# VectorE main loop: where in the step the low part of a step's projection is split off

A Trainium2 kernel in raw Bass, reviewed for correctness before it was run.

## The reference

~~~python
import math
import jax, jax.numpy as jnp
from jax import lax
import numpy as np
D_MODEL = 1024
BATCH = 1
SEQ = 1024
DEPTH = 1
HEAD_DIM = 64
N_HEADS_A = 8
N_HEADS_B = 4
N_HEADS_MEM = 4
W_A = N_HEADS_A * HEAD_DIM
W_B = N_HEADS_B * HEAD_DIM
W_M = N_HEADS_MEM * HEAD_DIM
MIX_WIDTH = W_A + W_B + W_M
DILATED_PATTERNS = ((128, 1), (512, 4), (2048, 16))
N_IDX_HEADS = 8
IDX_DIM = 64
TOPK_MAX = 256
N_MEM = 256
Q_BLOCK = 128
RMS_EPS = 1e-6
SPLIT_SIZES = (W_A, W_A, W_A, W_B, HEAD_DIM, HEAD_DIM, W_M, MIX_WIDTH,
               N_IDX_HEADS * IDX_DIM, IDX_DIM, N_IDX_HEADS)
IN_COLS = W_A * 3 + W_B + 2 * HEAD_DIM + W_M + MIX_WIDTH + N_IDX_HEADS * IDX_DIM + IDX_DIM + N_IDX_HEADS
kernel_name = "hybrid_dilated_dsa_memory_block"
def rms_norm(x, g):
    x32 = x.astype(jnp.float32)
    y = x32 * lax.rsqrt(jnp.mean(x32 * x32, axis=-1, keepdims=True) + RMS_EPS)
    return (y * g.astype(jnp.float32)).astype(x.dtype)
def alibi_slopes(n):
    return 2.0 ** (-8.0 * jnp.arange(1, n + 1, dtype=jnp.float32) / n)
def dilated_band_attention(q, k, v, slopes, window, dilation):
    B, T, H, Dh = q.shape
    band = window // dilation
    n = T // dilation
    nb = -(-n // band)
    n_pad = nb * band
    def to_sub(a):
        a = a.reshape(B, n, dilation, H, Dh).transpose(0, 2, 3, 1, 4)
        a = jnp.pad(a, ((0, 0), (0, 0), (0, 0), (0, n_pad - n), (0, 0)))
        return a.reshape(B, dilation, H, nb, band, Dh)
    def with_prev(a):
        prev = jnp.pad(a, ((0, 0), (0, 0), (0, 0), (1, 0), (0, 0), (0, 0)))[:, :, :, :-1]
        return jnp.concatenate([prev, a], axis=4)
    qs = to_sub(q)
    kb = with_prev(to_sub(k))
    vb = with_prev(to_sub(v))
    s = jnp.einsum('brhnqc,brhnkc->brhnqk', qs, kb).astype(jnp.float32) * (Dh ** -0.5)
    qi = jnp.arange(band)[:, None]
    ki = jnp.arange(2 * band)[None, :]
    dist = band + qi - ki
    blk = jnp.arange(nb)[:, None, None]
    valid = (dist >= 0) & (dist <= band) & (blk * band + ki - band >= 0)
    bias = -slopes[:, None, None, None] * (dist * dilation).astype(jnp.float32)[None, None]
    s = jnp.where(valid, s + bias, -jnp.inf)
    m = jnp.max(s, axis=-1, keepdims=True)
    p = jnp.exp(s - m)
    l = jnp.sum(p, axis=-1, keepdims=True)
    o = jnp.einsum('brhnqk,brhnkc->brhnqc', p.astype(vb.dtype), vb).astype(jnp.float32) / l
    lse = (m + jnp.log(l))[..., 0]
    o = o.reshape(B, dilation, H, n_pad, Dh)[:, :, :, :n].transpose(0, 3, 1, 2, 4).reshape(B, T, H, Dh)
    lse = lse.reshape(B, dilation, H, n_pad)[..., :n].transpose(0, 3, 1, 2).reshape(B, T, H)
    return o, lse
def dilated_mixture_attention(q, k, v, slopes):
    outs, lses = [], []
    for window, dilation in DILATED_PATTERNS:
        o, lse = dilated_band_attention(q, k, v, slopes, window, dilation)
        outs.append(o)
        lses.append(lse)
    wts = jax.nn.softmax(jnp.stack(lses, axis=0), axis=0)
    return jnp.sum(wts[..., None] * jnp.stack(outs, axis=0), axis=0)
def dsa_attention(qB, kB, vB, qI, kI, wI, slopes):
    B, T, H, Dh = qB.shape
    k_sel = min(TOPK_MAX, T // 4)
    nblk = T // Q_BLOCK
    pos = jnp.arange(T)
    def blocks(a):
        return a.reshape(B, nblk, Q_BLOCK, *a.shape[2:]).swapaxes(0, 1)
    def one_block(args):
        qb, qib, wib, tq = args
        logits = jnp.einsum('bqhc,bsc->bqhs', qib, kI).astype(jnp.float32) * (IDX_DIM ** -0.5)
        score = jnp.einsum('bqh,bqhs->bqs', wib.astype(jnp.float32) * (N_IDX_HEADS ** -0.5),
                           jax.nn.relu(logits))
        causal = pos[None, :] <= tq[:, None]
        score = jnp.where(causal, score, -jnp.inf)
        _, idx = lax.top_k(score, k_sel)
        gather = jax.vmap(lambda kv, ii: kv[ii])
        k_g = gather(kB, idx)
        v_g = gather(vB, idx)
        s = jnp.einsum('bqhc,bqkc->bhqk', qb, k_g).astype(jnp.float32) * (Dh ** -0.5)
        dist = (tq[:, None] - idx).astype(jnp.float32)
        s = s - slopes[None, :, None, None] * dist[:, None]
        admissible = (idx <= tq[:, None])[:, None]
        s = jnp.where(admissible, s, -jnp.inf)
        p = jax.nn.softmax(s, axis=-1)
        return jnp.einsum('bhqk,bqkc->bqhc', p.astype(v_g.dtype), v_g)
    out = lax.map(one_block, (blocks(qB), blocks(qI), blocks(wI), pos.reshape(nblk, Q_BLOCK)))
    return out.swapaxes(0, 1).reshape(B, T, H, Dh)
def memory_attention(q, k, v):
    s = jnp.einsum('bthc,bmhc->bhtm', q, k).astype(jnp.float32) * (q.shape[-1] ** -0.5)
    p = jax.nn.softmax(s, axis=-1)
    return jnp.einsum('bhtm,bmhc->bthc', p.astype(v.dtype), v)
def setup_inputs(seed: int = 0) -> dict:
    key = jax.random.key(seed)
    ks = jax.random.split(key, 8)
    f32 = jnp.float32
    x = jax.random.normal(ks[0], (BATCH, SEQ, D_MODEL), f32)
    mem = jax.random.normal(ks[1], (BATCH, N_MEM, D_MODEL), f32)
    g_in = 1.0 + 0.01 * jax.random.normal(ks[2], (DEPTH, D_MODEL), f32)
    g_mem = 1.0 + 0.01 * jax.random.normal(ks[3], (DEPTH, D_MODEL), f32)
    w_in = jax.random.normal(ks[4], (DEPTH, D_MODEL, IN_COLS), f32) * (D_MODEL ** -0.5)
    w_mem_kv = jax.random.normal(ks[5], (DEPTH, D_MODEL, 2 * W_M), f32) * (D_MODEL ** -0.5)
    w_out = jax.random.normal(ks[6], (DEPTH, MIX_WIDTH, D_MODEL), f32) * (MIX_WIDTH ** -0.5)
    g_final = 1.0 + 0.01 * jax.random.normal(ks[7], (D_MODEL,), f32)
    return {"x": x, "mem": mem, "g_in": g_in, "g_mem": g_mem, "w_in": w_in,
            "w_mem_kv": w_mem_kv, "w_out": w_out, "g_final": g_final}
def reference(x, mem, g_in, g_mem, w_in, w_mem_kv, w_out, g_final):
    B, T, _ = x.shape
    split_points = np.cumsum(np.array(SPLIT_SIZES))[:-1].tolist()
    slopes_a = alibi_slopes(N_HEADS_A)
    slopes_b = alibi_slopes(N_HEADS_B)
    for layer in range(DEPTH):
        h = rms_norm(x, g_in[layer])
        proj = h @ w_in[layer]
        qA, kA, vA, qB, kB, vB, qM, gate, qI, kI, wI = jnp.split(proj, split_points, axis=-1)
        qA = qA.reshape(B, T, N_HEADS_A, HEAD_DIM)
        kA = kA.reshape(B, T, N_HEADS_A, HEAD_DIM)
        vA = vA.reshape(B, T, N_HEADS_A, HEAD_DIM)
        qB = qB.reshape(B, T, N_HEADS_B, HEAD_DIM)
        qM = qM.reshape(B, T, N_HEADS_MEM, HEAD_DIM)
        qI = qI.reshape(B, T, N_IDX_HEADS, IDX_DIM)
        mem_n = rms_norm(mem, g_mem[layer])
        kvM = mem_n @ w_mem_kv[layer]
        kM, vM = jnp.split(kvM, 2, axis=-1)
        kM = kM.reshape(B, -1, N_HEADS_MEM, HEAD_DIM)
        vM = vM.reshape(B, -1, N_HEADS_MEM, HEAD_DIM)
        oA = dilated_mixture_attention(qA, kA, vA, slopes_a)
        oB = dsa_attention(qB, kB, vB, qI, kI, wI, slopes_b)
        oM = memory_attention(qM, kM, vM)
        o = jnp.concatenate([oA.astype(x.dtype).reshape(B, T, W_A),
                             oB.astype(x.dtype).reshape(B, T, W_B),
                             oM.astype(x.dtype).reshape(B, T, W_M)], axis=-1)
        o = o * jax.nn.silu(gate)
        x = x + o @ w_out[layer]
    return rms_norm(x, g_final)
_drawn_inputs = setup_inputs
def setup_inputs(seed=0):
    import zlib
    import numpy as np
    out = dict(_drawn_inputs(seed))
    spreads = {}
    factors = {'g_in': 4.214, 'g_mem': 8.0, 'g_final': 5.722}
    for name, (base, spread) in spreads.items():
        noise = np.random.default_rng([zlib.crc32(name.encode()), seed]).standard_normal(out[name].shape)
        drawn = base * np.exp(spread * noise) if base else spread * noise
        out[name] = __import__('jax').numpy.asarray(drawn.astype(out[name].dtype))
    for name, factor in factors.items():
        out[name] = (out[name] * factor).astype(out[name].dtype)
    return out
~~~

## The kernel before

This version passed the check below.

Parts that the change does not touch are left out, as marked.

~~~python
import math
from contextlib import ExitStack
import numpy as np
import concourse.bass as bass
from concourse import mybir
F32 = mybir.dt.float32
F32R = mybir.dt.float32r
ALU = mybir.AluOpType
ACT = mybir.ActivationFunctionType
AX_X = mybir.AxisListType.X
P = 128
T = 1024
D = 1024
KD = D // P
NT = T // P
N_MEM = 256
MT = N_MEM // P
DH = 64
HALF = 512
H_A, H_B, H_M, H_I = 8, 4, 4, 8
TOPK = 256
FIRST_TOPK = TOPK // P
EPS = 1e-6
BIG = 1e30
C_QA, C_KA, C_VA = 0, 512, 1024
C_QB = 1536
C_KB = C_QB + H_B * DH
C_VB = C_KB + DH
C_QM = C_VB + DH
C_GATE = C_QM + H_M * DH
C_QI = C_GATE + 1024
C_KI = C_QI + H_I * DH
C_WI = C_KI + DH
PAIRS = [("M", 0, 6), ("A", 0, 0), ("A", 1, 1), ("A", 2, 2), ("A", 3, 3), ("B", 0, 4), ("B", 1, 5), ("M", 1, 7)]
NP = len(PAIRS)
STEPS = NP * NT
GATES_WITH = {NP - 3: [NP - 3, NP - 1], NP - 1: []}
# ... lines 38 to 56 left out
W_TILES = w_tiles()
W_OF = {(what, p): n for n, (what, p, _) in enumerate(W_TILES)}
N_W = len(W_TILES)
PRE_W = W_OF["q", 0] + 1
SLOT = {"k": 0, "kvB": 0, "gate": 2, "v": 4, "q": 6}
Q_SLOT = [0] * (NP - 1) + [2]
# ... lines 63 to 66 left out
ENDING = {0: (("gate", NP - 2), 0), 1: (("q", NP - 1), 0), 3: (("gate", NP - 2), 1), 5: (("q", NP - 1), 1)}
LAST_GATE_AT = [(NP - 3, 4), (NP - 3, 5)]
# ... lines 69 to 79 left out
LAST_A = NP - 4
LAST_A_QUERIES = [5, 7]
OPENED = {(LAST_A, 4), (LAST_A, 6), (NP - 2, 4)}
def opens(s):
    return pair_of_step(s) in OPENED
def projection_of_step(s):
    p, i = pair_of_step(s)
    if p == NP - 2:
# ... lines 88 to 91 left out
    for what, at in SLOT.items():
        if (what, p) == ("q", LAST_A):
            continue
        w = W_OF.get((what, p if what == "gate" else p + 1))
        if w is not None and w >= PRE_W and i in (at, at + 1) and (what, p) != ("gate", NP - 1):
            return w, i - at
    if (p, i) in LAST_GATE_AT:
        return W_OF["gate", NP - 1], LAST_GATE_AT.index((p, i))
    return None
def coming(s):
    return min([projection_of_step(q)[0] for q in range(s, STEPS) if projection_of_step(q)], default=N_W)
WO_AT = {STEPS - NT - 6: [0], STEPS - NT - 4: [1, 2], STEPS - NT - 3: [3], STEPS - NT - 2: [4, 5],
         STEPS - NT - 1: [6], STEPS - NT: [7]}
WO_ROOM = [0, 1, 2, 3, 4, 0, 1, 4]
MIXED_ROOM = [3, 2]
OUT_TILES = [4, 5, 6, 7, 0, 1, 2, 3]
OUT_UNITS = [(t, b) for t in OUT_TILES for b in range(2)]
LATE = [4, 5, 6, 7]
FILL_OUT = {STEPS - 8: (None, None, (4, 0)), STEPS: (None, None, (3, 1))}
for _n in range(7):
    FILL_OUT[STEPS - 7 + _n] = (OUT_UNITS[2 * _n + 1], None, OUT_UNITS[2 * _n + 2])
LENT_OUT = [u for u in OUT_UNITS if u[1] == 0]
EARLY_ROWS = [0, 1, 2]
SHARED_ROW = 3
MIDDLE_ROWS = [4, 5]
LAST_ROWS = [6, 7]
MIX_AT = {STEPS - NT - 1: [0], STEPS - NT: [1], STEPS - 7: [2], STEPS - 6: [3],
          STEPS - 5: [4], STEPS - 4: [5], STEPS - 3: [6], STEPS - 2: [7]}
PART_AT = {STEPS - NT - 3: (NP - 2, 0), STEPS - NT: (NP - 2, 1), STEPS - 4: (NP - 1, 0), STEPS: (NP - 1, 1)}
PARTS = list(PART_AT.values())
PART_SLOT = {NP - 2: 6, NP - 1: 4}
# ... lines 123 to 132 left out
def v_turn_of_step(s):
    if s == 0 or projection_of_step(s - 1) is None:
        return None
    w, b = projection_of_step(s - 1)
    return (W_TILES[w][1], b) if W_TILES[w][0] in ("v", "kvB") else None
V_TURNS = [v_turn_of_step(s) for s in range(STEPS) if v_turn_of_step(s)]
def v_turns_before(p, b):
    return V_TURNS.index((p, b))
IDX_TILES = list(range(FIRST_TOPK, NT))
PAIRS_I = H_I // 2
IDX_UNITS = [(i, 2 * j + a) for j in range(PAIRS_I) for a in range(2) for i in IDX_TILES]
PER_PAIR = 2 * len(IDX_TILES)
HELD_UNITS = 2
X_OFF = {i: sum(P * (q + 1) for q in range(FIRST_TOPK, i)) for i in IDX_TILES}
X_COLS = sum(P * (q + 1) for q in IDX_TILES)
K_SLOT = [2, 4]
ROUNDS = TOPK // 8
HALVINGS = 12
NEVER = -3e38
PORTIONS = HALVINGS + 5
REACH_AFTER = 8
# ... lines 154 to 160 left out
def choice_plan():
    stream = [(n, slot) for n in range(len(IDX_TILES)) for slot in range(PORTIONS)]
    portions, settled, reaches, s = {}, {}, {}, 1
    while stream:
        for place, room in enumerate(choice_room(s)):
# ... lines 166 to 168 left out
            while stream and room > 0:
                n, slot = stream.pop(0)
                room -= slot > 0
                portions[s, place].append((n, slot))
                assert slot <= HALVINGS or n - 1 not in settled.values() or s > max(settled)
                if slot == REACH_AFTER and n + 1 < len(IDX_TILES):
                    reaches[s] = n + 1
# ... lines 176 to 179 left out
CHOICE_AT, SETTLED_AT, REACH_AT = choice_plan()
# ... lines 181 to 196 left out
def build_program(nc, x, mem, g_in, g_mem, w_in, w_mem, w_out, g_final, dist_tab, a_tab, out):
    with ExitStack() as ctx:
        def sb(name, shape, dt=F32):
            return ctx.enter_context(nc.sbuf_tensor(name, shape, dt))
        def sem(name):
            return ctx.enter_context(nc.semaphore(name))
# ... lines 203 to 217 left out
        mixed_dram = nc.dram_tensor("mixed_scratch", (NP - 2, P, T), F32, kind="Internal").ap()
# ... lines 219 to 259 left out
        s_ps = [ctx.enter_context(nc.psum_tensor(f"s_ps{a}", [P, T], F32)) for a in range(2)]
        pt_both = ctx.enter_context(nc.psum_tensor("pt_ps", [P, 2, 4, P], F32))
        pt_ps = [pt_both[:, a, :, :] for a in range(2)]
        idx_ps = [s_ps[0][:, :], s_ps[1][:, :], pt_both[:, :, :, :].rearrange("p a b c -> p (a b c)")]
        o_ps = ctx.enter_context(nc.psum_tensor("o_ps", [P, HALF], F32))
        j_ps = ctx.enter_context(nc.psum_tensor("j_ps", [P, HALF], F32))
# ... lines 266 to 359 left out
        n_pre = len(uses)
        steps_of_uses = [s for s in range(STEPS) if projection_of_step(s)]
        uses += [("w", *projection_of_step(s)) for s in steps_of_uses]
        use_number = {u: m for m, u in enumerate(uses)}
        key_uses = [m for m, (kind, w, _) in enumerate(uses) if kind == "w" and W_TILES[w][0] in ("kIwI", "kvB")]
        bank_ids = []
# ... lines 366 to 376 left out
        def out_bank(t, b):
            return s_ps[0][:, HALF:T] if (t, b) in LENT_OUT else j_ps[:, :]
        def is_split(m):
            kind, w, _ = uses[m]
            if kind == "w":
                return W_TILES[w][0] in ("kIwI", "qI", "k", "kvB", "q")
            return kind == "mem" and w < 2
        def splits(m):
            return sum(is_split(q) for q in range(m))
        def free_before(m):
            return max([q + 1 for q in range(m) if bank_ids[q] == bank_ids[m]] + [n_pre if m >= n_pre else 0])
# ... lines 388 to 391 left out
        def projected(w):
            return use_number[("w", w, 1)] + 1
        def raw_of(w):
            return w_raws[w == 1]
        block = ctx.enter_context(nc.Block())
        @block.sync
        def _(sp):
# ... lines 399 to 410 left out
            def load_wm(w):
                if w >= 2:
                    sp.wait_ge(j_done, use_number["mem", w - 2, 0] + 1)
                sp.dma_start(wm_raw[:, w % 2], wm_k[:, :, P * w:P * w + P]).then_inc(wm_in[w % 2], 16)
            sp.dma_start(g_rows[0:KD, :], g_in.rearrange("l (k p) -> (l k) p", p=P)).then_inc(rows_in, 16)
# ... lines 416 to 594 left out
        def _(act):
# ... lines 596 to 718 left out
            for what, n, k in idx_schedule(uses):
# ... lines 720 to 726 left out
                elif k == KD - 1:
                    evacuate(n)
                    if uses[n][0] == "w" and uses[n][2] == 1:
                        split_hi(uses[n][1] + 2)
            m = use_number["w", W_OF["q", 0], 0]
            evacuate(m)
            evacuate(m + 1)
# ... lines 734 to 778 left out
            for s in range(STEPS + 1):
# ... lines 780 to 782 left out
                if s < STEPS:
                    exponent(s, 0)
                if s < STEPS and not wide:
                    exponent(s, 1)
                if s >= 1 and len(chunks(s - 1)) == 2:
# ... lines 788 to 790 left out
                if s < STEPS:
                    if v_turn_of_step(s):
                        keep_values(*v_turn_of_step(s))
                    while next_w < min(coming(s) + 2, N_W):
                        split_hi(next_w)
                        next_w += 1
                    if projection_of_step(s):
                        evacuate(m)
                        m += 1
                    for n in wo_of_step(s):
                        act.wait_ge(wo_in[WO_ROOM[n]], 16 * (len(rooms_before(n)) + 1))
                        act.wait_ge(j_done, use_number["w", N_W - 1, n // 4] + 1)
                        act.activation(wo_chunk(wo_hi, n), wo_raw[WO_ROOM[n]].rearrange("p (b c) -> p b c", b=2),
                                       ACT.Copy).then_inc(wo_hi_ready, 1)
# ... lines 805 to 828 left out
        def _(dve):
# ... lines 830 to 887 left out
                low(v)
            square_sum(7)
            scale_rows(4, 8, 6)
            def split_low(m):
                kind, w, b = uses[m]
                bank = bank_of(m)
                if kind == "mem":
                    dve.wait_ge(j_free, m + 1)
                    dve.scalar_tensor_tensor(out=km[:, w, 1, :], in0=bank[:, 0:N_MEM], scalar=1.0,
                                             in1=km[:, w, 0, :].bitcast(F32), op0=ALU.mult,
                                             op1=ALU.subtract).then_inc(j_split, 1)
                    return
                what, p, _ = W_TILES[w]
                at = first_token(m)
                cut = slice(HALF * b + at, HALF * b + HALF)
                dve.wait_ge(j_free, m + 1)
                def part(dst, rows, hi, scale=1.0):
                    return dve.scalar_tensor_tensor(out=dst, in0=bank[rows, at:], scalar=scale, in1=hi.bitcast(F32),
                                                    op0=ALU.mult, op1=ALU.subtract)
                lower, upper, both = slice(0, DH), slice(DH, P), slice(0, P)
                if what in ("kIwI", "kvB"):
                    part(kk_b[lower, 1, cut], lower, kk_b[lower, 0, cut])
                    last = part(kk_b[upper, 1, cut], lower, kk_b[lower, 0, cut])
                elif what == "k":
                    slot = K_SLOT[p % 2]
                    last = part(qk[both, slot + 1, cut], both, qk[both, slot, cut])
                elif what == "qI":
                    part(q_i[upper, 2 * p, cut], lower, q_i[lower, 2 * p, cut], DH ** -0.5)
                    last = part(q_i[lower, 2 * p + 1, cut], upper, q_i[upper, 2 * p + 1, cut], DH ** -0.5)
                elif PAIRS[p][0] != "B":
                    hi, lo = qk[:, Q_SLOT[p], cut], qk[:, Q_SLOT[p] + 1, cut]
                    last = part(lo, both, hi, query_scale(p, 0))
                else:
                    hi, lo = qk[:, Q_SLOT[p], cut], qk[:, Q_SLOT[p] + 1, cut]
                    part(lo[lower, :], lower, hi[lower, :], query_scale(p, 0))
                    last = part(lo[upper, :], upper, hi[upper, :], query_scale(p, 1))
                last.then_inc(j_split, 1)
            split_low(0)
            for v in range(KD, 2 * KD):
                low(v)
            split_low(1)
            scale_rows(NT, NT + MT, 8)
            split_low(2)
            split_low(3)
            def largest(i):
                dve.tensor_reduce(reach[:, i - FIRST_TOPK:i - FIRST_TOPK + 1], x_slice(i), AX_X, ALU.max,
                                  apply_absolute_value=True).then_inc(reach_ready, 1)
            dve.wait_ge(j_free, use_number[("wturn", 0, 0)] + 1)
            for what, u, k in idx_schedule(uses):
                if what == "fill":
                    if k == KD - 1 and is_split(u):
                        split_low(u)
                    continue
                i, h = IDX_UNITS[u]
                dve.wait_ge(relu_ready, u + 1)
                n = P * (i + 1)
                wt = w_i[:, i, h:h + 1]
                if h == 0:
                    dve.tensor_scalar(x_slice(i), relu[u % 4][:, 0:n], wt, None, ALU.mult).then_inc(idx_added, 1)
                else:
                    dve.wait_ge(idx_added, u - len(IDX_TILES) + 1)
                    dve.scalar_tensor_tensor(out=x_slice(i), in0=relu[u % 4][:, 0:n], scalar=wt, in1=x_slice(i),
                                             op0=ALU.mult, op1=ALU.add).then_inc(idx_added, 1)
            for b in range(2):
                split_low(use_number["w", W_OF["q", 0], b])
            dve.wait_ge(idx_added, len(IDX_UNITS))
            largest(IDX_TILES[0])
            def choose(t, slot):
                xs, n = x_slice(t), P * (t + 1)
                level, step, count, extra, flag, late = (tk[:, c:c + 1] for c in (0, 1, 2, 3, 5, 4))
                some = picked[:, 0:n]
                if slot == 0:
                    dve.wait_ge(idx_masked, t - FIRST_TOPK + 1)
                    link(dve.tensor_scalar(rungs[:, 1, :], rungs[:, 0, :], reach[:, t - FIRST_TOPK:t - FIRST_TOPK + 1],
                                           None, ALU.mult))
                    link(dve.memset(level, 0.0))
                elif slot <= HALVINGS:
                    link(dve.tensor_scalar(unread[:, 0:n], xs, level, None, ALU.is_ge, ALU.add, accum_out=count))
                    link(dve.tensor_scalar(step, count, float(TOPK), rungs[:, 1, slot - 1:slot], ALU.is_ge, ALU.mult))
                    link(dve.tensor_scalar(level, level, rungs[:, 1, slot:slot + 1], step, ALU.subtract, ALU.add))
                elif slot == HALVINGS + 1:
                    if t > FIRST_TOPK:
                        dve.wait_ge(mask_ready, t - FIRST_TOPK)
                    link(dve.tensor_scalar(level, rungs[:, 1, HALVINGS:], -1.01, level, ALU.mult, ALU.add))
                    link(dve.tensor_scalar(some, xs[:, ::-1], level, None, ALU.is_lt, ALU.add, accum_out=count))
                    link(dve.tensor_scalar(extra, count, -1.0, float(n - TOPK), ALU.mult, ALU.add))
                elif slot == HALVINGS + 2:
                    link(dve.scalar_tensor_tensor(out=some, in0=some, scalar=NEVER, in1=xs[:, ::-1],
                                                  op0=ALU.mult, op1=ALU.subtract))
                    link(dve.tensor_scalar(late, extra, 7.5, None, ALU.is_gt))
                    dve.tensor_scalar(flag, extra, -0.5, late, ALU.is_lt, ALU.add).then_inc(spoiled, 1)
                elif slot == HALVINGS + 3:
                    if t == FIRST_TOPK:
                        dve.wait_ge(eight_ready, 1)
                    link(dve.max(cut8[:, 0, :], some))
                    link(dve.scalar_tensor_tensor(out=cut8[:, 0, :], in0=eight[:, :], scalar=extra,
                                                  in1=cut8[:, 0, :], op0=ALU.is_lt, op1=ALU.mult))
                    link(dve.tensor_scalar(cut8[:, 1, :], eight[:, :], extra, NEVER, ALU.is_ge, ALU.mult))
                    link(dve.scalar_tensor_tensor(out=cut8[:, 2, :], in0=cut8[:, 0, :], scalar=1.0, in1=cut8[:, 1, :],
                                                  op0=ALU.mult, op1=ALU.add))
                elif slot == HALVINGS + 4:
                    link(dve.match_replace(out=some, in_to_replace=cut8[:, 2, :], in_values=some, imm_value=NEVER))
            def settle(t):
                xs, n = x_slice(t), P * (t + 1)
                dve.wait_ge(spoiled_any, t - FIRST_TOPK + 1)
                rows = dve.value_load(failed[0:1, 0:1], min_val=0, max_val=P)
                with dve.If(rows > 0):
                    with dve.Fori(0, ROUNDS):
                        dve.max(cut8[:, 0, :], xs)
                        dve.drain()
                        dve.match_replace(out=xs, in_to_replace=cut8[:, 0, :], in_values=xs, imm_value=NEVER)
                        dve.drain()
                    dve.tensor_scalar(picked[:, 0:n], xs[:, ::-1], -2e38, NEVER, ALU.is_ge, ALU.mult)
                dve.drain().then_inc(topk_done, 1)
            def choose_portions(s, place):
                for n, slot in CHOICE_AT.get((s, place), []):
                    choose(IDX_TILES[n], slot)
            def add_bias(s, a):
                p, i = pair_of_step(s)
                g = PAIRS[p][0]
                n = P * key_tiles(s)
                dve.wait_ge(scored[a], s + 1)
                if s >= 2:
                    dve.wait_ge(pt_done[a], CHUNK0[s - 1])
                low_out = nmax[:, a, s % 2:s % 2 + 1]
                dst = prob[:, a, s % 2, 0:n]
                if g == "M":
                    dve.tensor_scalar(dst, s_ps[a][:, 0:n], 1.0, 3e38, ALU.mult, ALU.min,
                                      accum_out=low_out).then_inc(biased[a], 1)
                    return
                if g == "A":
                    if i == 0:
                        dve.wait_ge(bias_in, 32 * p)
                    table, scale = bias[:, a, T - n:T], 1.0
                else:
                    if i == 0:
                        dve.wait_ge(consts_in, 16)
                    if i >= FIRST_TOPK:
                        dve.wait_ge(mask_ready, i - FIRST_TOPK + 1)
                    table, scale = dist_of(i), slope_of(p, a)
                dve.tensor_tensor_reduce(dst, s_ps[a][:, 0:n], table, scale, 3e38, ALU.add, ALU.min,
                                         low_out).then_inc(biased[a], 1)
            def copy_probT(s, c):
                g = CHUNK0[s] + c
                dve.wait_ge(pt_done[1], g + 1)
                if g >= 2:
                    dve.wait_ge(pv_done, g - 1)
                n = len(chunks(s)[c])
                dve.tensor_copy(probT[:, g % 2, 1, 0:n, :], pt_ps[1][:, 0:n, :]).then_inc(pt_ready[1], 1)
            groups = [0]
            def invert_sums(p, g):
                for a in range(2):
                    dve.wait_ge(prob_ready[a], p * NT + 4 * g + 4)
                inverse = lsum[:, p % 2, 4 * g:4 * g + 4, :]
                link(dve.reciprocal(inverse, inverse))
                dve.tensor_copy(linv[:, :, :, :], inverse.unsqueeze(3).broadcast_to([P, 4, 2, DH])).then_inc(linv_ready, 1)
                groups[0] += 1
            def finish_group(p, g):
                dve.wait_ge(gate_ready, sum(w <= W_OF["gate", p] for (what, _), w in W_OF.items() if what == "gate"))
                dve.wait_ge(linv_turned, groups[0])
                cut = slice(HALF * g, HALF * g + HALF)
                dve.tensor_tensor(gates(p)[:, cut], pt_ps[0][:, :, :].rearrange("p a b -> p (a b)"),
                                  gates(p)[:, cut], ALU.mult).then_inc(linv_used, 1)
                dve.wait_ge(linv_used, groups[0])
                dve.wait_ge(pv_done, CHUNK0[p * NT + 4 * g + 4])
                dve.tensor_tensor(gates(p)[:, cut], o_ps[:, :], gates(p)[:, cut], ALU.mult).then_inc(og_ready, 1)
            def add_out(t, b):
                row = y_rows[t][:, HALF * b:HALF * b + HALF]
                dve.wait_ge(out_done, unit_number(t, b) + 1)
                dve.wait_ge(xr_in[t], 16)
                dve.tensor_tensor(row, out_bank(t, b), row, ALU.add).then_inc(y_added, 1)
            def add_last(n):
                row = y_rows[LATE[n]]
                dve.wait_ge(out_done, len(OUT_UNITS) + n + 1)
                dve.wait_ge(y_added, unit_number(LATE[n], 1) + 1)
                dve.tensor_tensor(row, s_ps[n % 2][:, :], row, ALU.add).then_inc(last_added, 1)
            def begin_norm(a, b):
                dve.wait_ge(ysq_ready, b)
                variance(a, b, yvar_ready)
            def end_norm(n, a, b):
                dve.wait_ge(yroot_ready, n + 1)
                inverse_root(a, b)
            def final_norm(t):
                dve.scalar_tensor_tensor(out=y_rows[t], in0=y_rows[t], scalar=stat[:, 3, t:t + 1], in1=gf_row,
                                         op0=ALU.mult, op1=ALU.mult).then_inc(y_final, 1)
            for s in range(STEPS + 1):
                p, i = pair_of_step(s)
                early = FILL_OUT.get(s, (None, None, None))
                wide = s < STEPS and key_tiles(s) > 4
                if s < STEPS:
                    add_bias(s, 0)
                if s < STEPS and not wide:
                    add_bias(s, 1)
                if s >= 1:
                    copy_probT(s - 1, 0)
                if wide:
                    add_bias(s, 1)
                if s >= 1 and (s - 1) % 4 == 3:
                    invert_sums(pair_of_step(s - 1)[0], (s - 1) % NT // 4)
                choose_portions(s, 0)
                if early[0]:
                    add_out(*early[0])
                if s >= 1 and len(chunks(s - 1)) == 2:
                    copy_probT(s - 1, 1)
                if early[1]:
                    add_out(*early[1])
                if s == STEPS:
                    begin_norm(0, len(EARLY_ROWS))
                    end_norm(0, 0, len(EARLY_ROWS))
                if s >= 1 and (s - 1) % 4 == 3:
                    finish_group(pair_of_step(s - 1)[0], (s - 1) % NT // 4)
                if s == STEPS:
                    dve.wait_ge(gf_in, 16)
                    for t in EARLY_ROWS:
                        final_norm(t)
                if early[2]:
                    add_out(*early[2])
                if s < STEPS and projection_of_step(s) and is_split(use_number["w", *projection_of_step(s)]):
                    split_low(use_number["w", *projection_of_step(s)])
                choose_portions(s, 1)
                if s in REACH_AT:
                    largest(IDX_TILES[REACH_AT[s]])
                if s in SETTLED_AT:
                    settle(IDX_TILES[SETTLED_AT[s]])
            for n in range(len(LATE) - 1):
                add_last(n)
            begin_norm(SHARED_ROW, LAST_ROWS[0])
            add_last(len(LATE) - 1)
            end_norm(1, SHARED_ROW, LAST_ROWS[0])
            dve.drain().then_inc(y_inverse, 1)
            final_norm(MIDDLE_ROWS[1])
            begin_norm(LAST_ROWS[0], NT)
            final_norm(MIDDLE_ROWS[0])
            end_norm(2, LAST_ROWS[0], NT)
            for t in LAST_ROWS:
                final_norm(t)
        @block.tensor
        def _(pe):
            pe.wait_ge(ident_ready, 2)
            def turn(v):
                half, k = v // KD, v % KD
                pe.wait_ge(x_ready, (NT // 2 - 1) * (half + 1))
                pe.wait_ge(x_scaled, half + 1)
                if v >= 6:
                    pe.wait_ge(lo_ready, v - 5)
                for c in range(4):
                    last = pe.transpose(turn_banks[v % 6][:, P * c:P * c + P], x_raw[4 * half + c][:, P * k:P * k + P],
                                        ident[:, :])
                last.then_inc(turned, 1)
            def turn_mem(n):
                if n == 0:
                    pe.wait_ge(x_ready, NT - 2 + MT)
                    pe.wait_ge(lo_ready, 2 * KD)
                for a in range(2):
                    for t in range(MT):
                        at = N_MEM * a + P * t
                        k = 2 * n + a
                        last = pe.transpose(turn_banks[n][:, at:at + P], x_raw[NT + t][:, P * k:P * k + P], ident[:, :])
                last.then_inc(mem_turned, 1)
            def fill(m, ks=range(KD)):
                kind, w, b = uses[m]
                bank = bank_of(m)
                if free_before(m) > 0 and ks[0] == 0:
                    wait_evacuated(pe, free_before(m) - 1)
                if kind == "mem":
                    if ks[0] == 0:
                        pe.wait_ge(wm_in[w % 2], 16 * (w // 2 + 1))
                        pe.wait_ge(mem_ready, KD)
                    for k in ks:
                        last = pe.matmul(bank[:, 0:N_MEM], wm_raw[:, w % 2, k, :], memT[:, k, :],
                                         start=(k == 0), stop=(k == KD - 1))
                elif kind == "memturn":
                    pe.wait_ge(j_free, use_number["mem", 3, 0] + 1)
                    for t in range(MT):
                        for f in range(2):
                            at = N_MEM * t + P * f
                            last = pe.transpose(bank[:, at:at + P], vmT[:, f, P * t:P * t + P], ident[:, :])
                elif kind == "wturn":
                    pe.wait_ge(j_free, use_number["w", 0, 1] + 1)
                    for t in range(NT):
                        last = pe.transpose(bank[:, H_I * t:H_I * t + H_I],
                                            w_iT[t // 4][:, P * (t % 4):P * (t % 4) + P], ident[0:H_I, 0:H_I])
                else:
                    if ks[0] == 0:
                        pe.wait_ge(w_lo_ready, w + 1)
                    n = width(w)
                    hi, lo = w_hl[:, w % 2, 0], w_hl[:, w % 2, 1]
                    passes = [(hi, h_hi), (hi, h_lo), (lo, h_hi)]
                    at = first_token(m)
                    for k in ks:
                        if m < 4:
                            pe.wait_ge(lo_ready, KD * b + k + 1)
                        for q, (a, c) in enumerate(passes):
                            last = pe.matmul(bank[0:n, at:], a[:, k, 0:n], c[:, k, HALF * b + at:HALF * b + HALF],
                                             start=(k == 0 and q == 0), stop=(k == KD - 1 and q == 2))
                if kind not in ("w", "mem") or ks[-1] == KD - 1:
                    last.then_inc(j_done, 1)
            def stay_busy(turns):
                for n in range(turns):
                    pe.transpose(j_ps[:, P * (n % 4):P * (n % 4) + P], ident[:, :], ident[:, :])
            pe.wait_ge(rows_in, 32)
            pe.transpose(o_ps[:, 0:2 * KD], g_rows[:, :], ident[0:2 * KD, 0:2 * KD]).then_inc(g_turned, 1)
            def turn_rows(half, rows):
                on_dve = 3 * half
                for n, r in enumerate(rows):
                    if r in (2, 7):
                        pe.wait_ge(x_scaled, half + 1)
                    else:
                        on_dve += 1
                        pe.wait_ge(x_ready, on_dve)
                    c = P * (r % 4)
                    for v in range(6):
                        bank = turn_banks[(KD * half + v) % 6]
                        last = pe.transpose(bank[:, c:c + P], x_raw[r][:, P * v:P * v + P], ident[:, :])
                        if n == 3:
                            last.then_inc(turned, 1)
            pe.wait_ge(squares_ready, 1)
            stay_busy(10)
            pe.wait_ge(squares_ready, 2)
            stay_busy(10)
            turn_rows(0, [0, 1, 2, 3])
            pe.wait_ge(g_ready, 1)
            fill(0, range(0, 2))
            turn(6)
            turn(7)
            fill(0, range(2, KD))
            fill(1)
            pe.wait_ge(lo_ready, KD)
            turn_rows(1, [4, 5, 7, 6])
            fill(2, range(0, 2))
            turn(KD + 6)
            turn(KD + 7)
            fill(2, range(2, KD))
            fill(3)
            for n in range(KD // 2):
                turn_mem(n)
            fill(4)
            def product(banks, q, keys_hi, keys_lo, i, n):
                q_hi, q_lo = qk[:, q, :], qk[:, q + 1, :]
                tile = slice(P * i, P * i + P)
                last = [None, None]
                for c in range(0, n, HALF):
                    keys = slice(c, min(c + HALF, n))
                    for m, (q, k) in enumerate([(q_hi, keys_hi), (q_lo, keys_hi), (q_hi, keys_lo)]):
                        for a in range(2):
                            rows = slice(DH * a, DH * a + DH)
                            last[a] = pe.matmul(banks[a][:, keys], q[rows, tile], k[rows, keys],
                                                start=(m == 0), stop=(m == 2))
                return last
            def score_unit(u):
                i, h = IDX_UNITS[u]
                if h % 2 == 0 and i == FIRST_TOPK:
                    wait_evacuated(pe, use_number["w", W_OF["qI", h // 2], 1])
                    if u == 0:
                        pe.wait_ge(k_copied, 2)
                        pe.wait_ge(mem_ready, KD)
                if u == 2:
                    wait_evacuated(pe, use_number["wturn", 0, 0])
                if u >= 3:
                    pe.wait_ge(relu_ready, u - 2)
                tile = slice(P * i, P * i + P)
                for c in range(0, P * (i + 1), HALF):
                    keys = slice(c, min(c + HALF, P * (i + 1)))
                    for n in range(2):
                        last = pe.matmul(idx_ps[u % 3][:, keys], q_i[:, h, tile], kk_i[:, n, keys],
                                         start=(n == 0), stop=(n == 1))
                last.then_inc(idx_scored, 1)
            for what, n, k in idx_schedule(uses):
                if what == "fill":
                    fill(n, range(k, k + 1))
                else:
                    score_unit(n)
            m = use_number["w", W_OF["q", 0], 0]
            for _ in range(3):
                fill(m)
                m += 1
            assert m == n_pre
            def scores(s):
                p, i = pair_of_step(s)
                g = PAIRS[p][0]
                if i % 4 == 0:
                    wait_evacuated(pe, use_number["w", W_OF["q", p], i // 4])
                    if ("kvB", p) in W_OF:
                        pe.wait_ge(k_copied, key_uses.index(use_number["w", W_OF["kvB", p], i // 4]) + 1)
                if s >= 1 and key_tiles(s) > 4 >= key_tiles(s - 1):
                    lent = [m for m, b in enumerate(bank_ids) if b == 3 and steps_of_uses[m - n_pre] < s]
                    wait_evacuated(pe, lent[-1])
                if s == 0:
                    pe.wait_ge(relu_ready, len(IDX_UNITS))
                else:
                    for a in range(2):
                        pe.wait_ge(biased[a], s)
                if g == "M":
                    hi, lo = (km[:, PAIRS[p][1], n, :] for n in range(2))
                elif g == "A":
                    hi, lo = (qk[:, K_SLOT[p % 2] + n, :] for n in range(2))
                else:
                    hi, lo = (kk_b[:, n, :] for n in range(2))
                last = product(s_ps, Q_SLOT[p], hi, lo, i, P * key_tiles(s))
                for a in range(2):
                    last[a].then_inc(scored[a], 1)
            def turn_prob(s, c):
                g = CHUNK0[s] + c
# ... lines 1291 to 1326 left out
            def turn_values(s):
                p, b = v_turn_of_step(s)
                pe.wait_ge(j_free, use_number["w", *projection_of_step(s - 1)] + 1)
                pe.wait_ge(pt_ready[0], CHUNK0[s])
                if s // 4 >= 1:
# ... lines 1332 to 1385 left out
            for s in range(STEPS + 1):
# ... lines 1387 to 1395 left out
                elif opened:
                    fill(m, range(KD // 2, KD))
                elif s < STEPS and projection_of_step(s):
                    fill(m, range(0, KD // 2 if two else KD))
                if early[0]:
                    project_out(*early[0])
                if two:
                    turn_prob(s - 1, 1)
                if s < STEPS and projection_of_step(s):
                    if two and not opened:
                        fill(m, range(KD // 2, KD))
                    m += 1
# ... lines 1408 to 1435 left out
_INS = ["x", "mem", "g_in", "g_mem", "w_in", "w_mem_kv", "w_out", "g_final"]
def kernel(**inputs):
# ... lines 1438 to 1444 left out
    for name in _INS + list(tables):
        a = _np.ascontiguousarray(tables[name] if name in tables else inputs[name])
        arrays[f"in_{name}_dram"] = a
        args.append(nc.dram_tensor(f"in_{name}_dram", a.shape, _mybir.dt.from_np(a.dtype), kind="ExternalInput").ap())
    args.append(nc.dram_tensor("out_0_dram", (1, T, D), F32, kind="ExternalOutput").ap())
# ... lines 1450 to 1453 left out
~~~

## The change

A projection's low part (bank minus its rounded high part) was split off on VectorE at the end of the step that computed it, in front of the next step's bias work. When the next step has no projection of its own, the change moves that split into the next step, after its bias adds and both probability copies. VectorE then reaches the next `add_bias` without first waiting for ScalarE's evacuation. Steps followed by another projection keep the split where it was, so the bank is free in time. The order of the splits, and so the meaning of `j_split`, stays the same.

~~~diff
--- before.py
+++ after.py
@@ -1069,8 +1069,10 @@
                 inverse_root(a, b)
             def final_norm(t):
                 dve.scalar_tensor_tensor(out=y_rows[t], in0=y_rows[t], scalar=stat[:, 3, t:t + 1], in1=gf_row,
                                          op0=ALU.mult, op1=ALU.mult).then_inc(y_final, 1)
+            def ends_in_split(s):
+                return s < STEPS and projection_of_step(s) and is_split(use_number["w", *projection_of_step(s)])
             for s in range(STEPS + 1):
                 p, i = pair_of_step(s)
                 early = FILL_OUT.get(s, (None, None, None))
                 wide = s < STEPS and key_tiles(s) > 4
@@ -1088,8 +1090,10 @@
                 if early[0]:
                     add_out(*early[0])
                 if s >= 1 and len(chunks(s - 1)) == 2:
                     copy_probT(s - 1, 1)
+                if s >= 1 and ends_in_split(s - 1) and not projection_of_step(s):
+                    split_low(use_number["w", *projection_of_step(s - 1)])
                 if early[1]:
                     add_out(*early[1])
                 if s == STEPS:
                     begin_norm(0, len(EARLY_ROWS))
@@ -1101,9 +1105,9 @@
                     for t in EARLY_ROWS:
                         final_norm(t)
                 if early[2]:
                     add_out(*early[2])
-                if s < STEPS and projection_of_step(s) and is_split(use_number["w", *projection_of_step(s)]):
+                if ends_in_split(s) and projection_of_step(s + 1):
                     split_low(use_number["w", *projection_of_step(s)])
                 choose_portions(s, 1)
                 if s in REACH_AT:
                     largest(IDX_TILES[REACH_AT[s]])
~~~

## The check

The check is the build for the chip, then a run in the instruction-level simulator with its race detector on. The run must end, and the outputs must be finite and agree with the reference within bounds. The ways it can end:

A. it passes
B. a data race: two accesses to the same memory (SBUF, PSUM or DRAM) that nothing orders, a PSUM bank conflict among them
C. a semaphore race: a wait that different increments can meet, or an increment or clear that is not ordered with a wait and can change what the wait sees
D. deadlock or hang: instructions wait on each other for ever, whether the build finds the cycle, the simulator stops, or the run times out
E. NaN or inf turns up in an output or on the way
F. wrong values: finite, but they differ from the reference by more than the check allows
G. a read of memory that was never written or still holds another tile's data, or an access out of bounds
H. the build refuses the kernel: no space, an operand or instruction that the hardware rules do not allow, or a check of the builder such as low-precision accumulation
I. the chip stops the program with an error

## The review, before the run

**Which steps move.** A split moves when `ends_in_split(s)` holds and `projection_of_step(s + 1)` is None. Pairs 0 to 3 have a projection in every step, so nothing moves there. Pair 4 (`LAST_A`) has kvB at 0 and 1, gate at 2 and 3, and the queries of pair 5 at `LAST_A_QUERIES = [5, 7]`. Pair 6 follows `ENDING`: gate at 0 and 3, queries of pair 7 at 1 and 5. Four splits move:
- q5 half 0, from step 37 to 38
- q5 half 1, from 39 to 40
- q7 half 0, from 49 to 50
- q7 half 1, from 53 to 54

**Counts and order.** Each split still runs exactly once, because the two conditions are complementary. Splits still run in use order, so `splits(m)` thresholds stay valid. At `s == STEPS`, `ends_in_split` is False before any lookup. Safe.

**Data read and written late.** `split_low` still waits `j_free`, reads the bank and the high part, and writes the low slot. Pair 5's queries are first needed in `scores(40)` (half 0) and `scores(44)` (half 1). Pair 7's are first needed in `scores(56)` and `scores(60)`. All go through `wait_evacuated`, and the moved splits come earlier than the waits. For `scores(44)` the split sits in step 40. Safe.

**The wide transition.** `scores` waits for the last lent bank when `key_tiles(s) > 4 >= key_tiles(s - 1)`. At steps 36, 44 and 52 the step before holds no moved split. Safe.

**Bank reuse, the doubtful place.** The new guard asks whether the next step has a projection. It does not ask whether the next step starts filling the bank. `OPENED = {(LAST_A, 4), (LAST_A, 6), (NP - 2, 4)}` names steps without a projection of their own in which PE begins the next one.

Step 38 is (4, 6). There PE opens q5 half 1 with the first four k. The second half follows in step 39 through `elif opened: fill(m, range(KD // 2, KD))`.

Both q5 halves are computed in wide steps. Steps 36 to 39 have five to eight key tiles, so both halves of both `s_ps` tensors hold scores. `pt_ps` and `o_ps` are also taken, which leaves `j_ps`. So `free_before(q5 half 1) - 1` is q5 half 0. The opening fill has `ks[0] == 0` and runs `wait_evacuated(pe, free_before(m) - 1)`, which has to include `j_split` for q5 half 0.

VectorE in step 38 now runs: `add_bias(38, 0)`, `copy_probT(37, 0)`, `add_bias(38, 1)`, `choose_portions`, `copy_probT(37, 1)`, and only then `split_low(q5 half 0)`. Step 37 has six key tiles, hence two chunks. `copy_probT(37, 1)` waits `pt_done[1]` for the second chunk, which PE supplies in `turn_prob(37, 1)`.

On PE, `if two: turn_prob(s - 1, 1)` stands after the chain that ends in `elif opened:` and `elif s < STEPS and projection_of_step(s):`. The first branch of that chain is left out. A branch exclusive with both of these, in that slot, fits `if opens(s): fill(m, range(0, KD // 2))`. If so, the cycle closes:
- PE's fill in step 38 waits for the split of q5 half 0.
- The split stands behind `copy_probT(37, 1)` on VectorE.
- That copy waits for `turn_prob(37, 1)`.
- `turn_prob(37, 1)` stands behind the fill on PE.

Before the change the split was the tail of step 37 and depended on nothing from PE's step 38.

The opening at (6, 4) is harmless, because the use before it is the unsplit gate at (6, 3). The splits moved into steps 40, 50 and 54 meet no opening fill. This deserves the least trust: the pair `OPENED` step 38 and the new guard. It would be harmless only if the hidden opening fill stood after `turn_prob(s - 1, 1)`.

**Races, numerics, build.** Readers of the low parts and refills of `j_ps` wait on `j_split`, so a later split delays them and does not race. Arithmetic, shapes and operands are unchanged.

Chances: A 0.14, B 0.02, C 0.01, D 0.79, E 0.005, F 0.02, G 0.005, H 0.005, I 0.005.

Forecast: D

## The result

The version deadlocked.

~~~text
DeadlockException: Deadlock detected!
simulate(): machine quiescent with 17 timeline(s) still parked — deadlock:
  core 0 I-1248: parked on SemWait { wait: SyncWait { sync_type: semaphore, id: 157, ant_name: Some("pt_done_a"), wait_mode: sem_ge_imm, wait_value: Some(52), wait_reg: None }, receive_overhead_ns: 4 }
  core 0 I-186: parked on SemWait { wait: SyncWait { sync_type: semaphore, id: 165, ant_name: Some("og_ready"), wait_mode: sem_ge_imm, wait_value: Some(10), wait_reg: None }, receive_overhead_ns: 0 }
  core 0 I-3171: parked on SemWait { wait: SyncWait { sync_type: semaphore, id: 158, ant_name: Some("pt_done_b"), wait_mode: sem_ge_imm, wait_value: Some(52), wait_reg: None }, receive_overhead_ns: 11 }
  core 0 I-415: parked on SemWait { wait: SyncWait { sync_type: semaphore, id: 131, ant_name: Some("w_hi_ready"), wait_mode: sem_ge_imm, wait_value: Some(27), wait_reg: None }, receive_overhead_ns: 35 }
  core 0 I-417: parked on DeviceAcquire { device: Engine { engine: Pool, component: WAIT_STAGE }, role: OTHER, parts: DeviceParts { mask: 65535, mode: 0 } }
  core 0 I-419: parked on DeviceAcquire { device: Engine { engine: Pool, component: WAIT_STAGE }, role: OTHER, parts: DeviceParts { mask: 65535, mode: 0 } }
  core 0 I-421: parked on DeviceAcquire { device: Engine { engine: Pool, component: WAIT_STAGE }, role: OTHER, parts: DeviceParts { mask: 65535, mode: 0 } }
  core 0 I-423: parked on DeviceAcquire { device: Engine { engine: Pool, component: WAIT_STAGE }, role: OTHER, parts: DeviceParts { mask: 65535, mode: 0 } }
  core 0 I-425: parked on DeviceAcquire { device: Engine { engine: Pool, component: WAIT_STAGE }, role: OTHER, parts: DeviceParts { mask: 65535, mode: 0 } }
  core 0 I-427: parked on DeviceAcquire { device: Engine { engine: Pool, component: WAIT_STAGE }, role: OTHER, parts: DeviceParts { mask: 65535, mode: 0 } }
  core 0 I-429: parked on DeviceAcquire { device: Engine { engine: Pool, component: WAIT_STAGE }, role: OTHER, parts: DeviceParts { mask: 65535, mode: 0 } }
  core 0 I-431: parked on DeviceAcquire { device: Engine { engine: Pool, component: WAIT_STAGE }, role: OTHER, parts: DeviceParts { mask: 65535, mode: 0 } }
  core 0 I-439: parked on DeviceAcquire { device: Engine { engine: Pool, component: ISSUE_QUEUE }, role: OTHER, parts: DeviceParts { mask: 65535, mode: 0 } }
  core 0 I-6914: parked on SemWait { wait: SyncWait { sync_type: semaphore, id: 135, ant_name: Some("j_split"), wait_mode: sem_ge_imm, wait_value: Some(33), wait_reg: None }, receive_overhead_ns
~~~

## The repair

A later version passed the same check. Against the failing version:

~~~diff
--- before.py
+++ after.py
@@ -1066,18 +1066,20 @@
                 variance(a, b, yvar_ready)
             def end_norm(n, a, b):
                 dve.wait_ge(yroot_ready, n + 1)
                 inverse_root(a, b)
             def final_norm(t):
                 dve.scalar_tensor_tensor(out=y_rows[t], in0=y_rows[t], scalar=stat[:, 3, t:t + 1], in1=gf_row,
                                          op0=ALU.mult, op1=ALU.mult).then_inc(y_final, 1)
             def ends_in_split(s):
                 return s < STEPS and projection_of_step(s) and is_split(use_number["w", *projection_of_step(s)])
+            def fills_in(s):
+                return s < STEPS and (projection_of_step(s) or opens(s))
             for s in range(STEPS + 1):
                 p, i = pair_of_step(s)
                 early = FILL_OUT.get(s, (None, None, None))
                 wide = s < STEPS and key_tiles(s) > 4
                 if s < STEPS:
                     add_bias(s, 0)
                 if s < STEPS and not wide:
                     add_bias(s, 1)
                 if s >= 1:
@@ -1085,34 +1087,34 @@
                 if wide:
                     add_bias(s, 1)
                 if s >= 1 and (s - 1) % 4 == 3:
                     invert_sums(pair_of_step(s - 1)[0], (s - 1) % NT // 4)
                 choose_portions(s, 0)
                 if early[0]:
                     add_out(*early[0])
                 if s >= 1 and len(chunks(s - 1)) == 2:
                     copy_probT(s - 1, 1)
-                if s >= 1 and ends_in_split(s - 1) and not projection_of_step(s):
+                if s >= 1 and ends_in_split(s - 1) and not fills_in(s):
                     split_low(use_number["w", *projection_of_step(s - 1)])
                 if early[1]:
                     add_out(*early[1])
                 if s == STEPS:
                     begin_norm(0, len(EARLY_ROWS))
                     end_norm(0, 0, len(EARLY_ROWS))
                 if s >= 1 and (s - 1) % 4 == 3:
                     finish_group(pair_of_step(s - 1)[0], (s - 1) % NT // 4)
                 if s == STEPS:
                     dve.wait_ge(gf_in, 16)
                     for t in EARLY_ROWS:
                         final_norm(t)
                 if early[2]:
                     add_out(*early[2])
-                if ends_in_split(s) and projection_of_step(s + 1):
+                if ends_in_split(s) and fills_in(s + 1):
                     split_low(use_number["w", *projection_of_step(s)])
                 choose_portions(s, 1)
                 if s in REACH_AT:
                     largest(IDX_TILES[REACH_AT[s]])
                 if s in SETTLED_AT:
                     settle(IDX_TILES[SETTLED_AT[s]])
             for n in range(len(LATE) - 1):
                 add_last(n)
             begin_norm(SHARED_ROW, LAST_ROWS[0])
~~~

## Which parts matter

Each of these was run through the same check:

- only the part of the repair at lines 1075 to 1075 (from `for s in range(STEPS + 1):`) of the failing version: deadlocked, as before
- the repair without its part at lines 1109 to 1109 (from `if ends_in_split(s) and projection_of_step(s + 1):`) of the failing version: deadlocked, as before

## Why

**The fault.** The new guard asks the wrong question about the next step. `if s >= 1 and ends_in_split(s - 1) and not projection_of_step(s):` moves a split into step s when that step has no projection of its own. A step in `OPENED` also has none, yet PE starts filling a projection bank there. One moved split meets such a step: the first half of the queries for pair 5 (q5 half 0). `LAST_A_QUERIES = [5, 7]` computes it in step 37, pair 4 tile 5. Step 38, pair 4 tile 6, is in `OPENED`.

**The two code orders in step 38.**
- VectorE: `copy_probT(s - 1, 1)` stands first and the moved `split_low` of q5 half 0 right behind it.
- PE: the opening fill of q5 half 1 stands ahead of `turn_prob(s - 1, 1)`. The opening branch is left out. Its place is inferred from the chain that goes on with `elif opened:`, and the stalled counts agree.

PE's fill waits in `wait_evacuated(pe, free_before(m) - 1)` for the split of q5 half 0. VectorE has not reached that split, because it waits in `copy_probT(37, 1)` for the second chunk of step 37. PE would turn that chunk in `turn_prob(37, 1)`, behind the fill. The cycle is closed.

**The numbers.**
- Pair 0 has 8 chunks and pairs 1 to 3 have 12 each, so step 32 starts at chunk 44. Steps 32 to 35 add 4 and step 36 adds 2, so step 37 owns chunks 50 and 51. `dve.wait_ge(pt_done[1], g + 1)` with g = 51 is 52, the value parked on `pt_done_b`.
- Splits up to and including q5 half 0, counted from `is_split`: mem 2, kIwI 2, qI 8, k of pairs 1 to 4 8, kvB 2, q of pairs 0 to 4 10, q5 half 0 1. That is 33, the value parked on `j_split`.
- `scores(40)` would need the same 33. PE cannot be there, because `turn_prob(37, 1)` comes earlier and `pt_done_b` is still short of 52.
- `og_ready` 10 is the second group of pair 4, which VectorE finishes only in step 40. That wait is a consequence. The `pt_done_a`, `w_hi_ready` and Pool entries look the same, though their code is mostly left out.

**The repair.** `fills_in` adds `opens(s)` to the question. Two lines then use it:
- Line 1109, `if ends_in_split(s) and fills_in(s + 1):`, puts the q5 half 0 split back at the tail of step 37, where nothing from PE's step 38 is needed.
- Line 1094, `and not fills_in(s)`, keeps step 38 from issuing it too.

This cures the cycle, because the split again precedes the copy. The splits moved into steps 40, 50 and 54 meet no fill and stay moved.

The runs of parts agree. The definition alone (line 1075) changes nothing and deadlocks. The repair without line 1109 deadlocks too, and by the code for a different reason: line 1109 skips the split because `projection_of_step(38)` is None, and line 1094 skips it because `opens(38)` is true. It is then never issued. Line 1109 without line 1094 would issue it twice and put `j_split` one ahead (not run).

**Not settled.** The list is cut off and names no engine for I-6914. That it is PE's fill, and that `pt_done_b` is `pt_done[1]`, is inferred from the code and the counts.

## On a chip

The same cycle would hang a chip until the execute times out. The code makes each engine wait for work that the other has queued behind its own wait, and the Trainium skill's "Debugging Trainium Hangs" lists an unsatisfiable set of semaphore waits as a cause of hangs. Its PSUM page has VectorE strictly first in, first out and PE's matmuls in program order, so neither engine would step past its wait.

## The review in hindsight

The review was right in letter and in cause. The deciding step was to set the guard against `OPENED`: "It does not ask whether the next step starts filling the bank." It then laid out VectorE's order and PE's order in step 38 and closed the cycle through `copy_probT(37, 1)` and `turn_prob(37, 1)`.

It argued from which banks are taken that the opening fill must wait for q5 half 0. The parked `j_split` value of 33 bears this out. It also said openly that the opening branch was inferred and named the one placement that would be harmless.

It cleared the opening at (6, 4) and the splits moved into steps 40, 50 and 54. The repair leaves those where the change put them and passes.

## What to carry to other kernels

When work that frees a bank is moved later on one engine, list every place where another engine starts to refill that bank, early or partial fills included, and not only the steps that a schedule function names. Then check whether the moved work now stands behind a wait whose producer is queued after that refill. When one action is placed by two complementary conditions, change both together: here the repair without its second condition still deadlocked.
